# A change to a kernel

A Trainium2 kernel in raw Bass. Each change is traced through the code before it is run; then its result is given, and at the end why.

## The inputs

From the reference program:

~~~python
D_MODEL = 1024
BATCH = 1
SEQ = 512
DEPTH = 1
DEC_BATCH = 1
DEC_SEQ = 64
PAST_LEN = 512
CHUNK = 64
N_META = 16
QBLOCK = 128
EPS = 1e-6
D_SSM = 2 * D_MODEL
SSM_HEAD_DIM = 64
SSM_HEADS = D_SSM // SSM_HEAD_DIM
SSM_GROUPS = 8
SSM_HPG = SSM_HEADS // SSM_GROUPS
D_STATE = 128
CONV_W = 4
D_CONV = D_SSM + 2 * SSM_GROUPS * D_STATE
ATTN_HEADS = 16
ATTN_HEAD_DIM = 64
D_ATTN = ATTN_HEADS * ATTN_HEAD_DIM
D_FF = 2816
OFF_XBC = D_SSM
OFF_DT = OFF_XBC + D_CONV
OFF_Q = OFF_DT + SSM_HEADS
OFF_K = OFF_Q + D_ATTN
OFF_V = OFF_K + D_ATTN
OFF_F = OFF_V + D_ATTN
OFF_GS = OFF_F + ATTN_HEADS
OFF_GA = OFF_GS + D_MODEL
D_IN_PROJ = OFF_GA + D_MODEL
kernel_name = 'fox_ssd_gated_hybrid_stream'
~~~

The reference program's inputs, by name, type and shape:

~~~text
x_prompt: float32 [1, 512, 1024]
x_sample: float32 [1, 64, 1024]
cache_k: float32 [1, 1, 512, 16, 64]
cache_v: float32 [1, 1, 512, 16, 64]
cache_logf: float32 [1, 1, 512, 16]
state_ssm: float32 [1, 1, 32, 64, 128]
state_conv: float32 [1, 1, 3, 4096]
meta_tokens: float32 [16, 1024]
norm_ffn1: float32 [1, 1024]
ffn1_w_in: float32 [1, 1024, 5632]
ffn1_w_out: float32 [1, 2816, 1024]
norm_mix: float32 [1, 1024]
w_in: float32 [1, 1024, 11312]
conv_w: float32 [1, 4, 4096]
conv_b: float32 [1, 4096]
dt_bias: float32 [1, 32]
a_log: float32 [1, 32]
d_skip: float32 [1, 32]
f_bias: float32 [1, 16]
ssm_norm: float32 [1, 2048]
w_br_ssm: float32 [1, 2048, 1024]
w_br_attn: float32 [1, 1024, 1024]
w_out: float32 [1, 1024, 1024]
norm_ffn2: float32 [1, 1024]
ffn2_w_in: float32 [1, 1024, 5632]
ffn2_w_out: float32 [1, 2816, 1024]
norm_final: float32 [1024]
~~~

## The kernel

This version passes the check below. Parts that the changes do not touch are left out, as marked.

~~~python
from contextlib import ExitStack, contextmanager
import concourse.bass as bass
from concourse import mybir
F32 = mybir.dt.float32
F32R = mybir.dt.float32r
BF16 = mybir.dt.bfloat16
ALU = mybir.AluOpType
ACT = mybir.ActivationFunctionType
AX = mybir.AxisListType
P = 128
D = 1024
SAMPLE = 64
META = 16
SEQ = 512
PROMPT = META + SEQ
TOK = SAMPLE + PROMPT
PAST = 512
KT = D // P
FF = 2816
HEADS = 16
HD = 64
SSM_HEADS = 32
# ... lines 23 to 38 left out
TILES = 5
ROWS = [128, 128, 128, 128, TOK - 512]
HALF = TOK // 2
BANK = 512
PC_CONVW, PC_CONVB, PC_NORM, PC_SSMN, PC_STATE, PC_END = 0, 128, 160, 192, 208, 304
NORM_FFN1, NORM_MIX, NORM_FFN2, NORM_FINAL = range(4)
# ... lines 45 to 48 left out
CHUNKS = [(0, 64), (64, 128), (128, 256), (256, 384), (384, 512), (512, TOK)]
# ... lines 50 to 59 left out
    def up(self, k=1):
        self.n += k
        return self()
@contextmanager
def looped(eng, iters, counts, pers):
    base = [c.n for c in counts]
    with eng.Fori(0, iters) as i:
        for c, p in zip(counts, pers):
            c.i, c.per = i, p
        yield i
        moved = [c.n - b for c, b in zip(counts, base)]
        assert moved == list(pers), (moved, list(pers))
    for c, b, p in zip(counts, base, pers):
        c.i, c.per, c.n = None, 0, b + p * iters
# ... lines 74 to 82 left out
PRIMED = 2
MID = ["z", "x", "bc", "z", "x", "bc", "v", "q0", "q1", "k"]
# ... lines 85 to 87 left out
MID_SLOT = [1, 0] * (len(MID) // 2)
# ... lines 89 to 98 left out
    for step in steps:
# ... lines 100 to 105 left out
    for step in steps:
# ... lines 107 to 118 left out
    return tuple(step for step in steps if step[0] is not None)
def first_pieces(ahead, within=lambda n, t: ()):
    conv = {(1, 1): some(conv_steps(0, 0, ahead, SPREAD)),
            (2, 0): some(conv_steps(0, 0, ahead, NEXT) + conv_steps(0, 1, ahead, SPREAD)),
            (2, 1): some(conv_steps(0, 1, ahead, NEXT) + conv_steps(0, 2, ahead, SPREAD))}
    order = []
    for piece in pieces([0, 1, 2], ahead):
        n, t = piece[1:3]
        inner = tuple(sorted(within(n, t) + conv.get((n, t), ()), key=lambda x: x[0]))
        order.append(piece[:4] + (inner,))
    return with_splits(order)
def ssd_window(duos, g):
    before = {6: [("rows", 1, 0)] * (g == 0)}
# ... lines 132 to 148 left out
    for at, piece in enumerate(pieces(duos)):
# ... lines 150 to 163 left out
    at = [step[1:3] for step in order].index((0, 2))
    return [("rows", 0, 1)] + order[:at] + [("cache",)] + order[at:]
def gates_window():
    order, half = [], 0
    for at, piece in enumerate(pieces(range(DUOS, DUOS + GATE_DUOS))):
# ... lines 169 to 182 left out
        if at == 6:
            order.append(("stage", 0))
# ... lines 185 to 191 stand in the diff
def shared(n, c):
# ... lines 193 to 204 left out
    before = PAST if t == 0 else t * P - SAMPLE
# ... lines 206 to 208 left out
def fox_ssd_hybrid_kernel(nc, x_prompt, x_sample, cache_k, cache_v, cache_logf, state_ssm, state_conv,
# ... lines 210 to 215 left out
    with ctx:
        def sb(name, shape, dt=F32, scope=ctx):
            return scope.enter_context(nc.sbuf_tensor(name, shape, dt))
        def sem(name):
            return ctx.enter_context(nc.semaphore(name))
# ... lines 221 to 223 left out
        acs_rows = nc.dram_tensor("acs_rows", [SSM_HEADS, TOK], F32).ap()
        bias0_rows = nc.dram_tensor("bias0_rows", [HEADS, 2, PAST + P], F32).ap()
        biasp_rows = nc.dram_tensor("biasp_rows", [HEADS, PROMPT], F32).ap()
        raw = sb("raw", [P, 2, KT, 256])
        wh = sb("wh", [P, 2, KT, 256], F32R)
        wl = sb("wl", [P, 2, KT, 256], F32R)
        xah = sb("xah", [P, KT, TOK], F32R)
        xal = sb("xal", [P, KT, TOK], F32R)
        ident = sb("ident", [P, P])
        ones = sb("ones", [P, P])
# ... lines 234 to 236 left out
        par = sb("par", [P, PC_END])
        parh = sb("parh", [P, PC_NORM])
        dsk = sb("dsk", [P, SSM_HEADS])
# ... lines 240 to 246 stand in the diff
            return ps[0:rows, b * BANK + at:b * BANK + at + n]
        def halves(b, rows=P, half=HALF):
# ... lines 249 to 255 left out
        FFN_BUFFERS = {"h": ([P, KT], F32), "xbh": ([P, KT], F32R), "xbl": ([P, KT], F32R),
                       "act": ([P], F32), "full": ([P, 2], F32), "rs": ([P], F32), "ss": ([P], F32)}
# ... lines 258 to 267 stand in the diff
            tsteps = sb("tsteps", [48, TOK], F32, s)
            tsum = sb("tsum", [48, TOK], F32, s)
            tdec = sb("tdec", [32, TOK], F32, s)
            tstack = sb("tstack", [P, TOK], F32, s)
            tcm = sb("tcm", [16, SAMPLE + META], F32, s)
            tcs = sb("tcs", [16, PAST + SAMPLE + META], F32, s)
            nb0 = sb("nb0", [16, 2, PAST + P], F32, s)
            nbp = sb("nbp", [16, PROMPT], F32, s)
            clf = sb("clf", [P, 4, 16], F32, s)
            lft = sb("lft", [P, TILES, 64], F32, s)
            one16 = sb("one16", [16, PAST], F32, s)
        with ExitStack() as s:
            qz = sb("qz", [P, 4, TOK], F32, s)
# ... lines 281 to 284 left out
            xp = sb("xp", [P, 4, CW], F32, s)
# ... lines 286 to 297 stand in the diff
                xd = sb("xd", [P, 2, 256], F32, g)
# ... lines 299 to 313 left out
            with ExitStack() as g:
                bias = sb("bias", [P, 2, PAST + P + PROMPT], F32, g)
# ... lines 316 to 322 left out
                mx = sb("mx", [P, 4], F32, g)
# ... lines 324 to 329 stand in the diff
            ytok = gates[:, 0:9, :].rearrange("p a b -> p (a b)")[:, 0:TILES * D].rearrange(
                "p (t c) -> p t c", t=TILES)
        x_in = sem("x_in")
        par_in, consts, par_T, par_ready = sem("par_in"), sem("consts"), sem("par_T"), sem("par_ready")
        raw_ready = [sem("raw_ready0"), sem("raw_ready1")]
        hi_ready, split_done, key_split = sem("hi_ready"), sem("split_done"), sem("key_split")
        cleared = sem("cleared")
        lin_out, act_free, dve_free = sem("lin_out"), sem("act_free"), sem("dve_free")
        gated, full_ready, xhi_ready, x_ready = sem("gated"), sem("full_ready"), sem("xhi_ready"), sem("x_ready")
# ... lines 339 to 344 stand in the diff
        heads_left, ssd_left = sem("heads_left"), sem("ssd_left")
        z_used, hist_ready = sem("z_used"), sem("hist_ready")
        tap0_ready, taps_done, tanh_ready, cv_done = sem("tap0_ready"), sem("taps_done"), sem("tanh_ready"), sem("cv_done")
        brow_in, sraw_in, sraw_T, sini_ready = sem("brow_in"), sem("sraw_in"), sem("sraw_T"), sem("sini_ready")
        dec_ready, cst_T, cst_ready, cst_out = sem("dec_ready"), sem("cst_T"), sem("cst_ready"), sem("cst_out")
        xb_T, xb_ready, cb_ready, cbm_ready = sem("xb_T"), sem("xb_ready"), sem("cb_ready"), sem("cbm_ready")
# ... lines 351 to 369 left out
        def state_rows(s, g):
            return s[0, 0].rearrange("(g h) p n -> g (h p) n", h=4)[bass.ds(g, 1)].rearrange(
                "g (j q) n -> q (g j) n", q=P)
# ... lines 373 to 379 stand in the diff
        def _(sp):
            st = Stream()
            def load(slot, parts):
                sp.wait_ge(split_done, st.duo(PRIMED - 1))
                for dst, src in parts:
                    sp.dma_start(dst, src).then_inc(raw_ready[slot], 16)
# ... lines 386 to 444 left out
            def mid(now, steps):
                for step in flat(steps):
# ... lines 447 to 490 left out
                    elif kind == "half" and g in (10, 20):
                        hh = g // 10 + 1
                        sp.wait_ge(s_free, i * JOBS + (PRIMED + 5 * (hh - 1)))
                        load_bias(i, hh)
                    elif kind == "leave":
                        sp.wait_ge(oT_ready, i * 2 + (PRIMED + 2))
                        sp.dma_start(oa_spill[bass.ds(i * 2, 2)].rearrange("j p t -> p j t"), oT[:, :, :]).then_inc(oT_out, 16)
                        sp.wait_ge(k_out, i * 64 + 64)
                        sp.wait_ge(v_out, i * 64 + 64)
                        sp.wait_ge(oT_out, i * 16 + 16)
# ... lines 501 to 507 stand in the diff
            mid(3, LAST_STEPS)
# ... lines 509 to 523 left out
        def _(pool):
            chain = Count()
            def link(ins):
                ins.then_inc(gch, 1)
                pool.wait_ge(gch, chain.up())
# ... lines 529 to 551 left out
            for c0, _ in CHUNKS:
                pool.memset(scanm[0:32, c0:c0 + 1], 0.0)
# ... lines 554 to 561 stand in the diff
                             (tcol[0:32, 1:2], a_log.rearrange("o h -> h o"))):
                pool.dma_start(dst, src).then_inc(t_in, 16)
            pool.memset(one16[:, :], 1.0)
            pool.memset(tcol[0:32, 2:3], 1.0)
            link(pool.memset(tcol[32:48, 2:3], -1.0))
# ... lines 567 to 586 stand in the diff
                    hparts.up()
# ... lines 588 to 600 left out
            def mid(now, steps):
                for step in flat(steps):
# ... lines 603 to 608 stand in the diff
                            pool.wait_ge(yg_ready, now * 10 + (PRIMED + 5))
                        m, b = ROWS[t], (g + t) % 2
                        pool.wait_ge(act_free, freed(i, step[1], t))
                        settle()
                        link(pool.tensor_scalar(zt[0:m, b, :], zt[0:m, b, :], 1.0, None, ALU.add))
# ... lines 614 to 619 stand in the diff
                        hist = par[:, PC_STATE:PC_STATE + 96].rearrange("p (r t) -> p t r", r=3)
                        pool.memset(xp[:, :, CS_ + SAMPLE:CP_], 0.0)
                        pool.tensor_copy(xp[:, 0:2, 0:3], hist[:, bass.ds(i * 4 + 2 * g, 2), :])
                        pool.tensor_copy(xp[:, 2:3, 0:3], hist[:, bass.ds(i * 2 + (16 + g), 1), :])
                        pool.tensor_copy(xp[:, 3:4, 0:3], hist[:, bass.ds(i * 2 + (24 + g), 1), :]).then_inc(hist_ready, 1)
                    elif kind == "s1":
# ... lines 626 to 631 left out
                        for dst, src in ((xd, tokt[0:m, t, bass.ds(hs + 32, 4)]), (xdd, tokt[0:m, t, bass.ds(hs + 64, 4)]),
                                         (xsk, dsk[0:m, bass.ds(hs, 4)])):
                            last = pool.tensor_tensor(dst[0:m, b, :].rearrange("p (h c) -> p h c", h=4), xv,
# ... lines 635 to 640 left out
                    elif kind == "stage":
                        pool.wait_ge(heads_left, 4 + g)
# ... lines 643 to 645 left out
                        for c0, c1 in KEPT:
                            pool.dma_start(G2["h"][:, k0:k1, to:to + c1 - c0], oa_spill[k0:k1, :, c0:c1].rearrange("j p t -> p j t"))\
# ... lines 648 to 653 stand in the diff
            n = X_MIX + KT
            for src, t0 in ((os_spill, 0), (os_spill, KT)):
                with looped(pool, 4, [], []) as i:
                    for b in range(2):
                        pool.wait_ge(x_ready, i * 2 + (n + b - 1))
# ... lines 659 to 672 left out
        def _(act):
# ... lines 674 to 678 left out
            def link(ins):
                ins.then_inc(ach, 1)
                act.wait_ge(ach, chain.up())
# ... lines 682 to 700 left out
            def root(b):
                act.wait_ge(ss_summed, roots.up())
                act.activation(in_quarters(G["rs"][:, :]), spare(b, half), ACT.Sqrt, scale=1.0 / D, bias=epsb[:, 0:1])\
                    .then_inc(root_ready, 1)
            def upper_g(dst, m, which, src):
                act.activation(dst[:, m, 0:2 * half], src, ACT.Copy, scale=par[:, PC_NORM + KT * which + m:PC_NORM + KT * which + m + 1])\
                    .then_inc(xhi_ready, 1)
            def ffn(slots, hh, b, last=False):
# ... lines 709 to 715 left out
                for t0, nt in THIRDS:
# ... lines 717 to 744 left out
                    else:
                        for n, s in enumerate(slots * 2):
# ... lines 747 to 749 left out
                            for u in range(2):
# ... lines 751 to 756 stand in the diff
            for dst, src in (
# ... lines 758 to 772 left out
            act.activation(par[:, :], bank(3, PC_END), ACT.Copy).then_inc(par_ready, 1)
            act.wait_ge(par_ready, 1)
            act.mul(parh[:, :], par[:, 0:PC_NORM], 0.5).then_inc(par_ready, 1)
            for f in range(KT):
                act.wait_ge(lin_out, f + 1)
                upper_g(xah, f, NORM_FFN1, bank(4 + 2 * (f % 2), TOK))
# ... lines 779 to 790 stand in the diff
            act.wait_ge(t_in, 64)
            act.wait_ge(lin_out, st.out.up())
# ... lines 793 to 811 stand in the diff
                    t = k % 5
                    m, nb = ROWS[t], key_blocks(t)
# ... lines 814 to 827 left out
            def mid(now, steps):
                for step in flat(steps):
# ... lines 830 to 834 left out
                    elif kind == "lin":
                        i = now + step[3]
                        k, t, n, g = MID[g], step[2], g, g // 3
                        b, m = lin_bank(n, t), ROWS[t]
# ... lines 839 to 852 stand in the diff
                            act.activation(xp[:, j, CP_:CP_ + HALF - SAMPLE], bank(b, HALF - SAMPLE, at=SAMPLE), ACT.Copy)
                            act.activation(xp[:, j, CP_ + HALF - SAMPLE:CW], bank(b + 1, HALF), ACT.Copy).then_inc(act_free, 1)
                        elif k == "v":
                            act.activation(vt[0:m, t, :], bank(b, 256, m), ACT.Copy).then_inc(act_free, 1)
# ... lines 857 to 860 left out
                        elif k == "gate":
# ... lines 862 to 864 left out
                            act.activation(out[:, HALF - META:], bank(b + 1, HALF), ACT.Tanh, scale=0.5).then_inc(act_free, 1)
                        else:
                            act.activation(in_halves(kT[:, t, :]), halves(b), ACT.Copy).then_inc(act_free, 1)
# ... lines 868 to 873 stand in the diff
                        act.wait_ge(s_ready, i * 10 + (PRIMED + 5 * g))
                        act.activation(sini[:, :], bank(6, 256), ACT.Copy).then_inc(sini_ready, 1)
# ... lines 876 to 878 left out
                        act.activation(dec[:, :, 4], brow[:, :, TOK - 1], ACT.Exp).then_inc(dec_ready, 1)
# ... lines 880 to 997 left out
        def _(dve):
# ... lines 999 to 1003 left out
            def link(ins):
                ins.then_inc(dch, 1)
                dve.wait_ge(dch, chain.up())
# ... lines 1007 to 1010 left out
            def x_lower(dst, k, src, hi):
                dve.wait_ge(xhi_ready, xhi.up())
                dve.tensor_tensor(dst[:, bass.ds(k, 1), 0:2 * half], src, hi[:, bass.ds(k, 1), 0:2 * half].bitcast(F32), ALU.subtract)\
                    .then_inc(x_ready, 1)
            def lower_g(dst, hi, m, which):
                dve.wait_ge(xhi_ready, xhi.up())
                dve.scalar_tensor_tensor(out=dst[:, m, 0:2 * half], in0=G["h"][:, m, :],
                                         scalar=par[:, PC_NORM + KT * which + m:PC_NORM + KT * which + m + 1],
                                         in1=hi[:, m, 0:2 * half].bitcast(F32), op0=ALU.mult, op1=ALU.subtract).then_inc(x_ready, 1)
# ... lines 1020 to 1025 left out
                ins = dve.tensor_tensor(G["ss"][:, :], G["ss"][:, :], G["full"][:, m % 2, :], ALU.add)
# ... lines 1027 to 1030 left out
            def inverse():
                dve.wait_ge(root_ready, roots.up())
                dve.reciprocal(G["rs"][:, :], G["rs"][:, :]).then_inc(rs_ready, 1)
                dve.wait_ge(rs_ready, roots())
# ... lines 1035 to 1042 left out
            def ffn(slots, hh, hl, last=False):
# ... lines 1044 to 1048 left out
                    link(dve.tensor_tensor(in_halves(G["full"][:, n, :]), halves(4 * n + 2, half=half), rs, ALU.mult))
                    dve.wait_ge(gated, hid.up())
                    dve.tensor_tensor(G["full"][:, n, :], G["full"][:, n, :], G["act"][:, :], ALU.mult).then_inc(full_ready, 1)
# ... lines 1052 to 1058 left out
                for t0, nt in THIRDS:
# ... lines 1060 to 1079 left out
                    for n, s in enumerate(slots * 2):
                        if not (last and n == 3):
                            next_split(1 - s)
                        for u in range(2):
# ... lines 1084 to 1090 stand in the diff
            G = F1
            split(0)
            dve.wait_ge(par_ready, 1)
            for m in range(KT):
# ... lines 1095 to 1143 stand in the diff
                return ap.rearrange("p (h c) -> p h c", h=4)
            def stage(i, n):
                k = n - 2
                if k >= 0:
                    hh, t = k // 5, k % 5
# ... lines 1149 to 1153 left out
                if n < JOBS:
                    hh, t = n // 5, n % 5
# ... lines 1156 to 1161 left out
                    dve.sem_inc(met, 1)
                    dve.tensor_tensor_reduce(out=scores(t), in0=bank(4, w, m, at=BANK - before), in1=bs, scale=1.0, scalar=LEAST,
                                             op0=ALU.add, op1=ALU.min, accum_out=mx[0:m, n % 4:n % 4 + 1]).then_inc(s_free, 1)
            def mid(now, steps):
                for step in flat(steps):
# ... lines 1167 to 1172 stand in the diff
                            hparts.up()
                        else:
# ... lines 1175 to 1286 left out
            G = G2
# ... lines 1288 to 1336 left out
        def _(pe):
# ... lines 1338 to 1345 left out
            def unit(slot, j, xh, xl, nk, b, before_last=None, between=lambda at: None, tiles_after=None):
                for k in range(nk):
                    if tiles_after is not None:
                        pe.wait_ge(x_ready, tiles_after + k + 1)
                    if before_last is not None and k == nk - 1:
                        before_last()
                    for w, x in ((wh, xh), (wh, xl), (wl, xh)):
                        for a in range(2):
                            ins = pe.matmul(bank(b + a, half), w[:, slot, k, j * P:(j + 1) * P], x[:, k, a * half:(a + 1) * half],
                                            start=(k == 0 and w is wh and x is xh), stop=(k == nk - 1 and w is wl))
                        if k == nk - 1 and w is wl:
# ... lines 1357 to 1371 stand in the diff
                for a in range(4):
                    ins = pe.matmul(bank(b + a, half // 2, at=half), ones[:, :], G["ss"][:, a * half // 2:(a + 1) * half // 2],
                                    start=True, stop=True)
                ins.then_inc(ss_summed, 1)
# ... lines 1376 to 1408 left out
            def turn(out, in_):
                k = in_.shape[0]
                return pe.transpose(out, in_, ident[0:k, 0:k])
            G = F1
# ... lines 1413 to 1424 left out
            def opening(at):
                if at % 3 == 2 and at // 3 + 2 < KT:
                    feature_tile(at // 3 + 2)
                if at == 3 * KT - 1:
                    pe.wait_ge(act_free, KT)
            feature_tile(0)
            feature_tile(1)
# ... lines 1432 to 1453 stand in the diff
                pe.wait_ge(pt_ready, i * JOBS + (k + 1))
# ... lines 1455 to 1503 left out
            def mid(i, steps):
                for step in steps:
# ... lines 1506 to 1508 left out
                    elif kind == "lin":
                        n, t = step[1], step[2]
                        def between(now, within=step[4]):
                            mid(i, [inner for at, inner in within if at == now])
                        k, b = MID[n], lin_bank(n, t)
                        if t == 0:
                            duo_split()
# ... lines 1516 to 1531 stand in the diff
                        turn(bank(6, P), sraw[:, 0, :])
                        turn(bank(6, P, at=P), sraw[:, 1, :]).then_inc(sraw_T, 1)
                    elif kind == "cst":
                        pe.wait_ge(act_free, conv_in(i, g, 3))
# ... lines 1536 to 1632 left out
            pe.wait_ge(ss_ready, roots.up())
            for t in range(TILES):
                m = DENSE_ROWS[t]
# ... lines 1636 to 1642 stand in the diff
                    pe.wait_ge(fin_ready, f - 3)
# ... lines 1644 to 1669 left out
~~~

## The check

Each version is built for the chip and then run in the instruction-level simulator with its race detector on. The run must end, and the outputs must be finite and agree with the reference within bounds. A version can fail by a data race, a semaphore race, a deadlock, NaN or inf, wrong values, a read of memory that it has not written, or a refusal by the build. The simulator fills memory that was never written with NaN and refuses most reads of bytes that still belong to an earlier tile.

## Change 1, to the kernel above

~~~diff
--- before.py
+++ after.py
@@ -185,7 +185,13 @@
         order.append(piece[:4] + (tuple(inner),))
     assert half == 2 * STAGES
     return with_splits(order)
-FIRST_STEPS = [("rows", 0, 0)] + first_pieces(0)
+OPENING = {(0, 0): ((20, ("rsrow",)),),
+           (0, 1): ((2, ("norm", 0)), (4, ("t1",)), (10, ("norm", 1)), (16, ("norm", 2))),
+           (0, 2): ((2, ("norm", 3)), (12, ("norm", 4)), (20, ("t1a",))),
+           (0, 3): ((2, ("norm", 5)), (10, ("t2",)), (12, ("clf",)), (14, ("norm", 6)), (20, ("t2a",))),
+           (0, 4): ((2, ("norm", 7)), (10, ("norm", 8)), (12, ("t3",))),
+           (1, 0): ((12, ("t4",)),)}
+FIRST_STEPS = [("rows", 0, 0)] + first_pieces(0, lambda n, t: OPENING.get((n, t), ()))
 SSD_STEPS = ssd_window([3, 4, 5], 0) + ssd_window([6, 7, 8, 9], 1)
 LOOP_STEPS = SSD_STEPS + heads_window()
 LAST_STEPS = SSD_STEPS + gates_window()
@@ -240,7 +246,7 @@
         tokt = sb("tokt", [P, TILES, P])
         scanm = sb("scanm", [48, TOK])
         epsb = sb("epsb", [P, 1])
-        rcol = sb("rcol", [P, 8])
+        rcol = sb("rcol", [P, 16])
         ps = ctx.enter_context(nc.psum_tensor("ps", [P, 8 * BANK], F32))
         passed, met = sem("passed"), sem("met")
         def bank(b, n, rows=P, at=0):
@@ -258,10 +264,11 @@
         def ffn_buffers(scope, tag, names, tok):
             return {n: sb(n + tag, FFN_BUFFERS[n][0] + [tok], FFN_BUFFERS[n][1], scope) for n in names}
         with ExitStack() as s:
-            F1 = ffn_buffers(s, "1", ("h", "xbh", "xbl", "act", "full", "rs", "ss"), TOK)
+            F1 = ffn_buffers(s, "1", ("h", "rs", "full", "xbh", "xbl", "act", "ss"), TOK)
             xin = sb("xin", [P, TILES, D], F32, s)
             prow = sb("prow", [P, 3, P], F32, s)
         with ExitStack() as s:
+            sb("t_behind_h", [P, KT + 3, TOK], F32, s)
             tcol = sb("tcol", [48, 8], F32, s)
             tx = sb("tx", [48, TOK], F32, s)
             tb = sb("tb", [48, TOK], F32, s)
@@ -286,12 +293,12 @@
             cvt = sb("cvt", [P, 2, CO], F32, s)
             th = sb("th", [P, CO], F32, s)
             brow = sb("brow", [P, 4, TOK], F32, s)
-            zs = sb("zs", [P, 2, TILES, 256], F32, s)
+            dec = sb("dec", [P, 4, TILES], F32, s)
+            sini = sb("sini", [P, 256], F32, s)
             zt = sb("zt", [P, 2, 256], F32, s)
             zr = sb("zr", [P, 2, 256], F32, s)
-            sini = sb("sini", [P, 256], F32, s)
+            zs = sb("zs", [P, 2, TILES, 256], F32, s)
             sraw = sb("sraw", [P, 2, P], F32, s)
-            dec = sb("dec", [P, 4, TILES], F32, s)
             cv = sb("cv", [P, 4, TOK], F32, s)
             with ExitStack() as g:
                 xbt = sb("xbt", [P, 2, 384], F32, g)
@@ -324,6 +331,10 @@
                 rsum = sb("rsum", [P, 4], F32, g)
                 rinv = sb("rinv", [P, 4], F32, g)
         with ExitStack() as s:
+            sb("x_behind_z", [P, 19516], F32, s)
+            xuh = sb("xuh", [P, KT, TOK], F32R, s)
+            xul = sb("xul", [P, KT, TOK], F32R, s)
+        with ExitStack() as s:
             G2 = ffn_buffers(s, "2", ("xbh", "full", "act", "rs"), DENSE)
             gates = sb("gates", [P, 2 * KT, DENSE], F32, s)
             G2.update(ffn_buffers(s, "2", ("h", "xbl", "ss"), DENSE))
@@ -339,6 +350,7 @@
         sq_ready, sq_used, ss_ready, ss_summed = sem("sq_ready"), sem("sq_used"), sem("ss_ready"), sem("ss_summed")
         root_ready, rs_ready, a_ready, sc_ready = sem("root_ready"), sem("rs_ready"), sem("a_ready"), sem("sc_ready")
         hi_part = sem("hi_part")
+        rsb_T, rsb_ready, odd_ready = sem("rsb_T"), sem("rsb_ready"), sem("odd_ready")
         h_out, h_back = sem("h_out"), sem("h_back")
         dch, ach, gch = sem("dch"), sem("ach"), sem("gch")
         t_pool, t_dve, t_act, t_pe, t_in, t_out = (sem("t_" + n) for n in ("pool", "dve", "act", "pe", "in", "out"))
@@ -373,7 +385,7 @@
         def scores(t):
             before, n = score_span(t)
             return p0[:, 0:n] if t == 0 else pp[0:ROWS[t], t % 2, SAMPLE:SAMPLE + n]
-        X_MIX = KT + FF // P + KT
+        X_MIX = KT + FF // P + 2 * KT
         SPLITS_MIX = FF // P + 3 * 4 + 2
         block = ctx.enter_context(nc.Block())
         @block.sync
@@ -501,7 +513,17 @@
                         sp.sem_inc(heads_left, 1)
             for n in range(3):
                 load_mid(0, n)
-            sp.wait_ge(heads_left, 1)
+            sp.wait_ge(t_dve, 4)
+            sp.dma_start(acs_rows, tsum[0:32, :]).then_inc(t_out, 16)
+            sp.dma_start(bias0_rows, nb0[:, :, :]).then_inc(t_out, 16)
+            sp.dma_start(biasp_rows, nbp[:, :]).then_inc(t_out, 16)
+            sp.wait_ge(t_act, 4)
+            sp.dma_start(logf_sample[0, 0], lft[0:64, 0, 32:48]).then_inc(t_out, 16)
+            sp.dma_start(logf_prompt[0, 0, 0:64], lft[64:128, 0, 32:48]).then_inc(t_out, 16)
+            sp.dma_start(logf_prompt[0, 0, 64:448].rearrange("(t p) h -> p t h", p=P), lft[:, 1:4, 32:48]).then_inc(t_out, 16)
+            sp.dma_start(logf_prompt[0, 0, 448:528], lft[0:80, 4, 32:48]).then_inc(t_out, 16)
+            sp.wait_ge(t_out, 16 * 7)
+            sp.sem_inc(heads_left, 1)
             mid(0, FIRST_STEPS)
             with looped(sp, 3, st.all(), MID_PER[:3] + [0, 0, 0]) as i:
                 mid(i, LOOP_STEPS)
@@ -554,8 +576,6 @@
             pool.memset(scanm[32:48, 64:65], 0.0).then_inc(consts, 1)
             pool.wait_ge(dve_free, PRIMED + 3 * KT)
             pool.dma_start(h_spill, F1["h"][:, :, :].rearrange("p k t -> p (k t)")).then_inc(h_out, 16)
-            pool.wait_ge(h_out, 16)
-            pool.wait_ge(x_ready, X_MIX)
             for dst, src in ((clf[:, :, :], cache_logf[0, 0].rearrange("(a p) h -> p a h", p=P)),
                              (tcol[0:32, 0:1], dt_bias.rearrange("o h -> h o")),
                              (tcol[32:48, 0:1], f_bias.rearrange("o h -> h o")),
@@ -567,20 +587,6 @@
             pool.memset(tcol[:, 3:4], -1.0)
             pool.memset(nb0[:, 1, 0:PAST + SAMPLE], -NEG)
             pool.memset(nb0[:, 0, PAST + SAMPLE + META:], -NEG).then_inc(t_pool, 1)
-            pool.wait_ge(t_dve, 4)
-            pool.dma_start(acs_rows, tsum[0:32, :]).then_inc(t_out, 16)
-            pool.dma_start(bias0_rows, nb0[:, :, :]).then_inc(t_out, 16)
-            pool.dma_start(biasp_rows, nbp[:, :]).then_inc(t_out, 16)
-            pool.wait_ge(t_act, 4)
-            pool.dma_start(logf_sample[0, 0], lft[0:64, 0, 32:48]).then_inc(t_out, 16)
-            pool.dma_start(logf_prompt[0, 0, 0:64], lft[64:128, 0, 32:48]).then_inc(t_out, 16)
-            pool.dma_start(logf_prompt[0, 0, 64:448].rearrange("(t p) h -> p t h", p=P), lft[:, 1:4, 32:48]).then_inc(t_out, 16)
-            pool.dma_start(logf_prompt[0, 0, 448:528], lft[0:80, 4, 32:48]).then_inc(t_out, 16)
-            pool.wait_ge(t_out, 16 * 7)
-            for hh in range(4):
-                r = HD * (1 - hh % 2)
-                link(pool.memset(qz[r:r + HD, hh, :], 0.0))
-            pool.sem_inc(heads_left, 1)
             nsplit, hparts = Count(SPLITS_MIX), Count()
             def split_quarter(slot, c, cols, other):
                 if c < 3:
@@ -603,6 +609,12 @@
                     i, kind, g = now, step[0], step[1] if len(step) > 1 else 0
                     if kind == "split":
                         split_quarter(1 - MID_SLOT[g], step[2], split_cols(g), shared(g, step[2]))
+                    if kind == "norm":
+                        if g < KT and g % 2:
+                            pool.wait_ge(rsb_ready, 1)
+                            if g >= 2:
+                                pool.wait_ge(x_ready, X_MIX - KT + g - 1)
+                            pool.tensor_tensor(F1["full"][:, 1, :], F1["h"][:, g, :], F1["rs"][:, :], ALU.mult).then_inc(odd_ready, 1)
                     if kind == "lin" and MID[g] == "z":
                         i, t, g = now + step[3], step[2], g // 3
                         if t == 0 and step[3]:
@@ -614,6 +626,8 @@
                         pool.tensor_tensor(zs[0:m, g, t, :], zt[0:m, b, :], zr[0:m, b, :], ALU.mult).then_inc(z_used, 1)
                     elif kind == "lin" and MID[g] == "x" and step[2] == 0:
                         i, g = now + step[3], g // 3
+                        if steps is FIRST_STEPS:
+                            pool.wait_ge(heads_left, 1)
                         pool.wait_ge(taps_done, i * 8 + (PRIMED + 4 * g))
                         pool.wait_ge(cst_T, i * 2 + (PRIMED + g))
                         settle()
@@ -648,6 +662,9 @@
                                 .then_inc(stage_in[g], 16)
                             to += c1 - c0
             mid(0, FIRST_STEPS)
+            pool.wait_ge(h_out, 16)
+            pool.wait_ge(x_ready, X_MIX)
+            link(pool.memset(qz[:, :, :], 0.0))
             with looped(pool, 3, [chain, nsplit, hparts], [2 * TILES, 10, 30]) as i:
                 mid(i, LOOP_STEPS)
             mid(3, LAST_STEPS)
@@ -751,6 +768,8 @@
                                 st.out.up()
                                 m = 2 * n + u
                                 act.wait_ge(dve_free, PRIMED + st.dve(2 * KT + m + 1))
+                                if not last:
+                                    upper_g(xuh, m, NORM_MIX, G["h"][:, m, :])
                                 square(m)
                         st.dve.up(3 * KT)
             G = F1
@@ -779,12 +798,6 @@
                 act.activation(G["h"][:, f, :], bank(4 + 2 * (f % 2), TOK), ACT.Copy).then_inc(act_free, 1)
             act.wait_ge(act_free, KT)
             ffn((0, 1), F1["xbh"], 0)
-            root(4)
-            act.wait_ge(x_ready, KT + FF // P)
-            with looped(act, KT // 2, [scaled], [2]) as i:
-                for b in range(2):
-                    act.wait_ge(sc_ready, scaled.up())
-                    act.activation(xah[:, bass.ds(i * 2 + b, 1), :], G["full"][:, b:b + 1, :], ACT.Copy).then_inc(xhi_ready, 1)
             split(1, st.out())
             st.duo.up()
             act.wait_ge(t_pool, 1)
@@ -793,19 +806,9 @@
             act.activation(in_halves(tx[:, :]), halves(0, 48), ACT.Copy).then_inc(act_free, 1)
             st.act.up()
             act.activation(tcol[0:32, 4:5], tcol[0:32, 1:2], ACT.Exp).then_inc(t_act, 1)
-            act.wait_ge(t_dve, 1)
-            link(act.activation(tb[:, :], tb[:, :], ACT.Exp))
-            act.activation(tb[:, :], tb[:, :], ACT.Ln, bias=ones[0:48, 0:1]).then_inc(t_act, 1)
-            act.wait_ge(t_dve, 2)
-            act.activation(tdec[:, :], tdec[:, :], ACT.Exp)
-            act.activation(tstack[96:128, :], tsum[0:32, :], ACT.Exp).then_inc(t_act, 1)
-            act.wait_ge(t_pe, 2)
-            tk = bank(6, TILES * P).rearrange("p (t c) -> p t c", t=TILES)
-            act.activation(tokt[:, 0:4, :], tk[:, 0:4, :], ACT.Copy)
-            act.activation(tokt[0:80, 4, :], tk[0:80, 4, :], ACT.Copy)
-            lt = bank(4, TILES * 64).rearrange("p (t c) -> p t c", t=TILES)
-            act.activation(lft[:, 0:4, 0:48], lt[:, 0:4, 0:48], ACT.Copy)
-            act.activation(lft[0:80, 4, 0:48], lt[0:80, 4, 0:48], ACT.Copy).then_inc(t_act, 1)
+            act.wait_ge(ss_summed, roots.up())
+            act.activation(rcol[:, 0:4], bank(7, 4, at=504), ACT.Sqrt, scale=1.0 / D, bias=epsb[:, 0:1])
+            act.activation(rcol[0:80, 4:5], bank(7, 1, 80, at=508), ACT.Sqrt, scale=1.0 / D, bias=epsb[0:80, 0:1]).then_inc(root_ready, 1)
             def stage(i, n):
                 k = n - 1
                 if 0 <= k < JOBS:
@@ -839,14 +842,19 @@
                         act.wait_ge(lin_out, st.out.up())
                         if k == "z":
                             zb = (g + t) % 2
-                            if steps is FIRST_STEPS and t == 0:
-                                act.wait_ge(heads_left, 1)
                             act.wait_ge(z_used, i * 10 + (PRIMED + 5 * g + t - 1))
-                            act.activation(zt[0:m, zb, :], bank(b, 256, m), ACT.Tanh, scale=0.5)
-                            act.activation(zr[0:m, zb, :], bank(b, 256, m), ACT.Copy).then_inc(act_free, 1)
+                            if steps is FIRST_STEPS:
+                                act.wait_ge(rs_ready, roots())
+                                act.activation(zt[0:m, zb, :], bank(b, 256, m), ACT.Tanh, scale=rcol[0:m, 8 + t:9 + t])
+                                act.activation(zr[0:m, zb, :], bank(b, 256, m), ACT.Copy, scale=rcol[0:m, t:t + 1]).then_inc(act_free, 1)
+                            else:
+                                act.activation(zt[0:m, zb, :], bank(b, 256, m), ACT.Tanh, scale=0.5)
+                                act.activation(zr[0:m, zb, :], bank(b, 256, m), ACT.Copy).then_inc(act_free, 1)
                         elif k in ("x", "bc"):
                             j = t + (2 if k == "bc" else 0)
                             if j == 0:
+                                if steps is FIRST_STEPS:
+                                    act.wait_ge(heads_left, 1)
                                 act.wait_ge(taps_done, i * 8 + (PRIMED + 4 * g))
                                 act.wait_ge(cst_T, i * 2 + (PRIMED + g))
                             act.activation(xp[:, j, CS_:CS_ + SAMPLE], bank(b, SAMPLE), ACT.Copy)
@@ -868,6 +876,28 @@
                         st.act.up()
                         if t == OUTS[k] - 1:
                             st.duo.up()
+                    elif kind == "rsrow":
+                        act.wait_ge(rsb_T, 1)
+                        act.activation(F1["rs"][:, :], bank(4, TOK), ACT.Copy).then_inc(rsb_ready, 1)
+                    elif kind == "norm" and g < KT:
+                        act.wait_ge(odd_ready if g % 2 else sc_ready, g // 2 + 1)
+                        upper_g(xah, g, NORM_MIX, F1["full"][:, g % 2, :])
+                    elif kind == "t1a":
+                        act.wait_ge(t_dve, 1)
+                        link(act.activation(tb[:, :], tb[:, :], ACT.Exp))
+                        act.activation(tb[:, :], tb[:, :], ACT.Ln, bias=ones[0:48, 0:1]).then_inc(t_act, 1)
+                    elif kind == "t2a":
+                        act.wait_ge(t_dve, 2)
+                        act.activation(tdec[:, :], tdec[:, :], ACT.Exp)
+                        act.activation(tstack[96:128, :], tsum[0:32, :], ACT.Exp).then_inc(t_act, 1)
+                    elif kind == "t4":
+                        act.wait_ge(t_pe, 2)
+                        tk = bank(6, TILES * P).rearrange("p (t c) -> p t c", t=TILES)
+                        act.activation(tokt[:, 0:4, :], tk[:, 0:4, :], ACT.Copy)
+                        act.activation(tokt[0:80, 4, :], tk[0:80, 4, :], ACT.Copy)
+                        lt = bank(4, TILES * 64).rearrange("p (t c) -> p t c", t=TILES)
+                        act.activation(lft[:, 0:4, 0:48], lt[:, 0:4, 0:48], ACT.Copy)
+                        act.activation(lft[0:80, 4, 0:48], lt[0:80, 4, 0:48], ACT.Copy).then_inc(t_act, 1)
                     elif kind == "prep":
                         act.wait_ge(sraw_T, i * 2 + (PRIMED + g + 1))
                         act.wait_ge(yo_ready, i * 10 + (PRIMED + 5 * g))
@@ -1084,7 +1114,12 @@
                             m = 2 * n + u
                             add_to_h(m, 2 * (m % 4), True)
                             if m:
+                                if not last:
+                                    lower_g(xul, xuh, m - 1, NORM_MIX)
                                 gather(m - 1)
+                    if not last:
+                        dve.wait_ge(dve_free, st.dve(PRIMED))
+                        lower_g(xul, xuh, KT - 1, NORM_MIX)
                     gather(KT - 1)
             roots, hid, squares, hparts = Count(), Count(), Count(), Count()
             dve.wait_ge(consts, 2)
@@ -1095,49 +1130,14 @@
                 dve.wait_ge(act_free, m + 1)
                 lower_g(xal, xah, m, NORM_FFN1)
             ffn((0, 1), F1["xbh"], F1["xbl"])
-            inverse()
-            def scaled(i, k):
-                dve.scalar_tensor_tensor(out=G["full"][:, k % 2, :], in0=G["h"][:, bass.ds(i * 2 + k, 1), :].rearrange("p o t -> p (o t)"),
-                                         scalar=par[:, bass.ds(i * 2 + (PC_NORM + KT * NORM_MIX + k), 1)],
-                                         in1=G["rs"][:, :], op0=ALU.mult, op1=ALU.mult).then_inc(sc_ready, 1)
-            scaled(0, 0)
-            scaled(0, 1)
-            with looped(dve, KT // 2 - 1, [xhi], [2]) as i:
-                for b in range(2):
-                    x_lower(xal, i * 2 + b, G["full"][:, b:b + 1, :], xah)
-                    dve.wait_ge(x_ready, xhi())
-                    scaled(i, b + 2)
-            x_lower(xal, KT - 2, G["full"][:, 0:1, :], xah)
-            x_lower(xal, KT - 1, G["full"][:, 1:2, :], xah)
             split(1)
             st.duo.up()
             st.out.up()
-            dve.wait_ge(act_free, KT + 1)
-            link(dve.tensor_scalar(tx[:, :], tx[:, :], tcol[:, 0:1], tcol[:, 2:3], ALU.add, ALU.mult))
-            dve.scalar_tensor_tensor(out=tb[:, :], in0=tx[:, :], scalar=-1.0, in1=tx[:, :], op0=ALU.mult, op1=ALU.min)\
-                .then_inc(t_dve, 1)
-            dve.wait_ge(t_act, 2)
-            dve.tensor_scalar(tcol[0:32, 3:4], tcol[0:32, 4:5], -1.0, None, ALU.mult)
-            link(dve.scalar_tensor_tensor(out=tx[:, :], in0=tx[:, :], scalar=0.0, in1=tb[:, :], op0=ALU.max, op1=ALU.add))
-            link(dve.tensor_scalar(tsteps[:, :], tx[:, :], tcol[:, 3:4], None, ALU.mult))
-            link(dve.tensor_tensor_scan(tsum[:, :], scanm[:, :], tsteps[:, :], 0.0, ALU.mult, ALU.add))
-            for n, (c0, c1) in enumerate(CHUNKS):
-                last = dve.tensor_scalar(tdec[:, c0:c1], tsum[0:32, c0:c1], -1.0, tsum[0:32, c1 - 1:c1], ALU.mult, ALU.add)
-            last.then_inc(t_dve, 1)
-            dve.tensor_copy(tstack[0:32, :], tsum[0:32, :])
-            dve.tensor_copy(tstack[32:64, :], tx[0:32, :])
-            dve.wait_ge(t_act, 3)
-            dve.memset(tstack[96:128, SAMPLE:P], 0.0)
-            dve.tensor_tensor(tstack[64:96, :], tdec[:, :], tx[0:32, :], ALU.mult).then_inc(t_dve, 1)
-            link(dve.tensor_copy(tcm[:, :], tsum[32:48, 0:SAMPLE + META]))
-            dve.wait_ge(t_pe, 1)
-            link(dve.tensor_tensor_scan(tcs[:, 0:PAST], one16[:, :], bank(5, PAST, 16), tcm[:, SAMPLE + META - 1:SAMPLE + META],
-                                        ALU.mult, ALU.add))
-            dve.tensor_scalar(tcs[:, PAST:PAST + SAMPLE], tcm[:, 0:SAMPLE], tcs[:, PAST - 1:PAST], None, ALU.add)
-            link(dve.tensor_copy(tcs[:, PAST + SAMPLE:], tcm[:, SAMPLE:]))
-            dve.tensor_copy(nb0[:, 0, 0:PAST + SAMPLE + META], tcs[:, :])
-            dve.tensor_copy(nb0[:, 1, PAST + SAMPLE:], tsum[32:48, SAMPLE:P])
-            dve.tensor_copy(nbp[:, :], tsum[32:48, SAMPLE:]).then_inc(t_dve, 1)
+            dve.wait_ge(root_ready, roots.up())
+            dve.reciprocal(rcol[:, 0:4], rcol[:, 0:4])
+            link(dve.reciprocal(rcol[0:80, 4:5], rcol[0:80, 4:5]))
+            dve.tensor_scalar(rcol[:, 8:12], rcol[:, 0:4], 0.5, None, ALU.mult)
+            dve.tensor_scalar(rcol[0:80, 12:13], rcol[0:80, 4:5], 0.5, None, ALU.mult).then_inc(rs_ready, 1)
             def heads4(ap, m):
                 return ap.unsqueeze(2).to_broadcast([m, 4, HD])
             def by_head(ap):
@@ -1167,6 +1167,49 @@
                     i, kind, g = now, step[0], step[1] if len(step) > 1 else 0
                     if kind == "half" and g % 2 == 0:
                         stage(i, g // 2)
+                    elif kind == "norm":
+                        if g < KT and g % 2 == 0:
+                            dve.wait_ge(rsb_ready, 1)
+                            if g >= 2:
+                                dve.wait_ge(x_ready, X_MIX - KT + g - 1)
+                            dve.tensor_tensor(F1["full"][:, 0, :], F1["h"][:, g, :], F1["rs"][:, :], ALU.mult).then_inc(sc_ready, 1)
+                        if g:
+                            k = g - 1
+                            dve.wait_ge(xhi_ready, xhi.up())
+                            dve.scalar_tensor_tensor(out=xal[:, k, :], in0=F1["full"][:, k % 2, :],
+                                                     scalar=par[:, PC_NORM + KT * NORM_MIX + k:PC_NORM + KT * NORM_MIX + k + 1],
+                                                     in1=xah[:, k, :].bitcast(F32), op0=ALU.mult, op1=ALU.subtract).then_inc(x_ready, 1)
+                    elif kind == "t1":
+                        dve.wait_ge(act_free, KT + 1)
+                        dve.wait_ge(rsb_ready, 1)
+                        link(dve.tensor_tensor(tx[:, :], tx[:, :], F1["rs"][0:48, :], ALU.mult))
+                        link(dve.tensor_scalar(tx[:, :], tx[:, :], tcol[:, 0:1], tcol[:, 2:3], ALU.add, ALU.mult))
+                        dve.scalar_tensor_tensor(out=tb[:, :], in0=tx[:, :], scalar=-1.0, in1=tx[:, :], op0=ALU.mult, op1=ALU.min)\
+                            .then_inc(t_dve, 1)
+                    elif kind == "t2":
+                        dve.wait_ge(t_act, 2)
+                        dve.tensor_scalar(tcol[0:32, 3:4], tcol[0:32, 4:5], -1.0, None, ALU.mult)
+                        link(dve.scalar_tensor_tensor(out=tx[:, :], in0=tx[:, :], scalar=0.0, in1=tb[:, :], op0=ALU.max, op1=ALU.add))
+                        link(dve.tensor_scalar(tsteps[:, :], tx[:, :], tcol[:, 3:4], None, ALU.mult))
+                        link(dve.tensor_tensor_scan(tsum[:, :], scanm[:, :], tsteps[:, :], 0.0, ALU.mult, ALU.add))
+                        for n, (c0, c1) in enumerate(CHUNKS):
+                            ins = dve.tensor_scalar(tdec[:, c0:c1], tsum[0:32, c0:c1], -1.0, tsum[0:32, c1 - 1:c1], ALU.mult, ALU.add)
+                        ins.then_inc(t_dve, 1)
+                    elif kind == "t3":
+                        dve.tensor_copy(tstack[0:32, :], tsum[0:32, :])
+                        dve.tensor_copy(tstack[32:64, :], tx[0:32, :])
+                        dve.wait_ge(t_act, 3)
+                        dve.memset(tstack[96:128, SAMPLE:P], 0.0)
+                        dve.tensor_tensor(tstack[64:96, :], tdec[:, :], tx[0:32, :], ALU.mult).then_inc(t_dve, 1)
+                        link(dve.tensor_copy(tcm[:, :], tsum[32:48, 0:SAMPLE + META]))
+                        dve.wait_ge(t_pe, 1)
+                        link(dve.tensor_tensor_scan(tcs[:, 0:PAST], one16[:, :], bank(5, PAST, 16), tcm[:, SAMPLE + META - 1:SAMPLE + META],
+                                                    ALU.mult, ALU.add))
+                        dve.tensor_scalar(tcs[:, PAST:PAST + SAMPLE], tcm[:, 0:SAMPLE], tcs[:, PAST - 1:PAST], None, ALU.add)
+                        link(dve.tensor_copy(tcs[:, PAST + SAMPLE:], tcm[:, SAMPLE:]))
+                        dve.tensor_copy(nb0[:, 0, 0:PAST + SAMPLE + META], tcs[:, :])
+                        dve.tensor_copy(nb0[:, 1, PAST + SAMPLE:], tsum[32:48, SAMPLE:P])
+                        dve.tensor_copy(nbp[:, :], tsum[32:48, SAMPLE:]).then_inc(t_dve, 1)
                     elif kind == "split":
                         c, s = step[2], 1 - MID_SLOT[g]
                         if c < 3:
@@ -1357,15 +1400,15 @@
                             ins.then_inc(lin_out, 1)
                         between(3 * k + (w is wl) + (x is xl or w is wl))
                 st.out.up()
-            def token_tile(slot, t, b, between):
+            def token_tile(slot, t, b, between, xh, xl):
                 m = ROWS[t]
                 for k in range(KT):
-                    for w, x in ((wh, xah), (wh, xal), (wl, xah)):
+                    for w, x in ((wh, xh), (wh, xl), (wl, xh)):
                         ins = pe.matmul(bank(b, 256, m), x[:, k, t * P:t * P + m], w[:, slot, k, :],
-                                        start=(k == 0 and w is wh and x is xah), stop=(k == KT - 1 and w is wl))
+                                        start=(k == 0 and w is wh and x is xh), stop=(k == KT - 1 and w is wl))
                         if k == KT - 1 and w is wl:
                             ins.then_inc(lin_out, 1)
-                        between(3 * k + (w is wl) + (x is xal or w is wl))
+                        between(3 * k + (w is wl) + (x is xl or w is wl))
                 st.out.up()
             def sum_squares(b):
                 pe.wait_ge(ss_ready, roots.up())
@@ -1432,22 +1475,17 @@
             pe.wait_ge(par_ready, 1)
             xr.up(KT)
             ffn((0, 1), xah, xal, F1["xbh"], F1["xbl"], (1, 0, 11, 0), opening)
-            sum_squares(4)
             xr.up(KT)
             duo_split()
-            unit(0, 0, xah, xal, KT, 0, tiles_after=xr() - KT)
-            pe.wait_ge(t_in, 16 * 4)
-            for a in range(4):
-                ins = turn(bank(5, P, 16, at=a * P), clf[:, a, :])
-            ins.then_inc(t_pe, 1)
-            pe.wait_ge(t_dve, 3)
-            pe.wait_ge(t_act, 3)
+            pe.wait_ge(dve_free, st.dve(PRIMED - 3))
+            unit(0, 0, xuh, xul, KT, 0, tiles_after=xr() - KT)
+            st.act.up()
+            pe.wait_ge(ss_ready, roots.up())
             for t in range(TILES):
                 m = ROWS[t]
-                turn(bank(6, P, m, at=t * P), tstack[:, t * P:t * P + m])
-                ins = turn(bank(4, 48, m, at=64 * t), tsteps[:, t * P:t * P + m])
-            ins.then_inc(t_pe, 1)
-            st.act.up()
+                ins = pe.matmul(bank(7, 1, m, at=504 + t), F1["ss"][:, t * P:t * P + m], ones[:, 0:1], start=True, stop=True)
+            ins.then_inc(ss_summed, 1)
+            xr.up(KT)
             def give(i, k):
                 hh, t = k // 5, k % 5
                 m, nb = ROWS[t], key_blocks(t)
@@ -1516,16 +1554,39 @@
                             if k == "k":
                                 pe.wait_ge(key_split, i + 1)
                         if n == 0 and t == 0:
-                            pe.wait_ge(act_free, st.act(-1 if step[3] else 0))
-                            pe.wait_ge(t_act, 4)
+                            pe.wait_ge(act_free, st.act(-1))
                         else:
                             pe.wait_ge(act_free, st.act(-1))
                         st.act.up()
                         if k in ("z", "v"):
-                            token_tile(MID_SLOT[n], t, b, between)
+                            now_x = (xuh, xul) if steps is FIRST_STEPS else (xah, xal)
+                            token_tile(MID_SLOT[n], t, b, between, *now_x)
                         else:
-                            unit(MID_SLOT[n], t, xah, xal, KT, b, between=between)
+                            fresh = xr() - KT if steps is FIRST_STEPS and n == 1 and t == 0 else None
+                            unit(MID_SLOT[n], t, xah, xal, KT, b, between=between, tiles_after=fresh)
+                    elif kind == "rsrow":
+                        pe.wait_ge(rs_ready, roots())
+                        for t in range(TILES):
+                            m = ROWS[t]
+                            ins = pe.matmul(bank(4, m, at=t * P), rcol[0:m, t:t + 1].to_broadcast([m, P]), ident[0:m, 0:m],
+                                            start=True, stop=True)
+                        ins.then_inc(rsb_T, 1)
+                    elif kind == "clf":
+                        pe.wait_ge(t_in, 16 * 4)
+                        pe.wait_ge(rsb_ready, 1)
+                        for a in range(4):
+                            ins = turn(bank(5, P, 16, at=a * P), clf[:, a, :])
+                        ins.then_inc(t_pe, 1)
+                    elif kind == "t4":
+                        pe.wait_ge(t_dve, 3)
+                        pe.wait_ge(t_act, 3)
+                        for t in range(TILES):
+                            m = ROWS[t]
+                            turn(bank(6, P, m, at=t * P), tstack[:, t * P:t * P + m])
+                            ins = turn(bank(4, 48, m, at=64 * t), tsteps[:, t * P:t * P + m])
+                        ins.then_inc(t_pe, 1)
                     elif kind == "prep":
+                        pe.wait_ge(t_act, 4)
                         pe.wait_ge(oT_ready, i * 2 + PRIMED)
                         pe.wait_ge(sto_ready, i * 2 + (PRIMED + g))
                         pe.wait_ge(sraw_in, i * 32 + 16 * (g + 1))
@@ -1636,7 +1697,7 @@
                 ins = pe.matmul(bank(7, 1, m, at=504 + t), G["ss"][:, t * P:t * P + m], ones[:, 0:1], start=True, stop=True)
             ins.then_inc(ss_summed, 1)
             for f in range(KT):
-                pe.wait_ge(sc_ready, KT + f + 1)
+                pe.wait_ge(sc_ready, KT // 2 + f + 1)
                 if f == 3:
                     pe.wait_ge(root_ready, roots())
                 if f >= 4:
~~~

### Trace

**1. Hunks in order.**
- OPENING adds inner steps rsrow, norm 0–8, t1, t1a, clf, t2, t2a, t3, t4 to FIRST_STEPS.
- rcol grows to 16 columns.
- F1 order becomes h, rs, full, xbh, xbl, act, ss. The t buffers move behind `t_behind_h`. dec, sini and zs are reordered. xuh and xul are placed behind 19516 floats.
- Semaphores rsb_T, rsb_ready, odd_ready appear. X_MIX becomes 8+22+16=46.
- SP takes over the seven t_out DMAs and `heads_left`.
- Pool loses the h_out and X_MIX waits before the t loads, gains odd norms, and clears qz later.
- ACT writes xuh, takes roots into rcol, scales z, and gets the t steps.
- DVE writes xul, does even norms and all xal lowers, and gets t1–t3.
- PE runs dt and z on xuh/xul, sums squares into bank 7, and runs rsrow (banks 4–5), clf (5), t4 (6–7, 4). The first act_free wait changes, and the final sc_ready base becomes 4.

**2. Layout.** A TOK row is 592·4=2368 bytes. h, rs and full take 11 rows, 26048 bytes, exactly `KT + 3` rows. From the scope base, xbh is 26048–44992, xbl ends at 63936, act at 66304, ss at 68672, xin at 89152, prow at 90688. The t buffers total 27744 bytes (tcol 32, six rows 14208, tcm 320, tcs 2368, nb0 5120, nbp 2112, clf 256, lft 1280, one16 2048), so they span 26048–53792. They cover only xbh and xbl. xuh spans 78080–97024 and xul ends at 115968.

**3. Do the earlier t loads hit live xbh?** Pool keeps `pool.wait_ge(dve_free, PRIMED + 3 * KT)`. That is DVE's last read of FFN output, which follows PE's last matmul on xbh/xbl. ACT's tx write follows t_pool. The removed h_out wait protected h, which no t buffer covers now.

**4. Does xuh overwrite live xin or prow?** xin was transposed into h, and prow went through par_T. Both precede the third stage, where ACT waits for dve_free of tile m. Closed.

**5. xuh and xul counts.** ACT writes xuh m after h m. DVE lowers m-1 after waiting xhi_ready, which orders h and xuh; the last is lowered after its loop. x_ready goes 8, 30, 38. PE's dt unit has xr=38 and waits 31..38. Then `xr.up(KT)` gives 46, and the x unit at (1,0) waits 39..46.

**6. dt in banks 0 and 1.** Bank pair 0/1 was last read by `add_to_h(4, 0)`, the fifth of eight. `st.dve(PRIMED - 3)` asks for exactly five. Closed.

**7. Roots.** PE waits ss_ready, then writes bank 7 columns 504–508. DVE has finished bank 7 by then. ACT reads after ss_summed=2, DVE after root_ready=2; rcol[:,0:4] and column 4 are linked before being halved into 8..12. Rows 80–127 of column 4 are never written, and every reader uses m=80 for t=4. ACT is strict FIFO per the Trainium skill's TensorE page, so the increment on its second root covers the first.

**8. rsrow.** The stationary is rcol broadcast [m,128] and the moving operand is ident[m,m], giving r[token] on all 128 partitions. Outputs start at 0,128,256,384 in bank 4 and 512 in bank 5; none crosses a bank. `start=True` clears bits, not data (PSUM page), so neighbours survive. ACT copies after rsb_T. clf waits rsb_ready before writing bank 5, and PE's t4 comes later, so bank 4 is free too.

**9. Norm chain.** Even g uses full[0] on DVE, odd g full[1] on Pool. norm 0: sc_ready 1, ACT writes xah 0, DVE at norm 1 waits xhi and makes x_ready 39. norm 2 waits 38+1=39, norm 3 on Pool waits 40, norm 7 waits 44. norm 8 lowers k=7, making 46. In each case the slot's previous reader, ACT as well as DVE's lower, is complete. Even g gives sc_ready 1..4 and odd gives odd_ready 1..4, matching `g // 2 + 1`.

**10. t chain for a cycle.** t1 makes t_dve 1, after act_free 9 and rsb_ready; t1a makes t_act 2; t2 makes t_dve 2; t2a makes t_act 3; t3 needs t_pe 1 from clf at (0,3) and makes t_dve 4; t4 needs t_dve 3 and makes t_pe 2, then t_act 4. Pool norm 7 sits behind z tile 3, whose act_free needs t2a, which needs t2; DVE reaches t2 without norm 7. Acyclic.

**11. SP.** Three duos are loaded before SP blocks on t_dve 4 and t_act 4. Up to (1,0) the splits need at most duo 2. ACT's x tile waits heads_left in the lin body, and its t4 is an inner step of the same piece. `flat` is left out; inner steps must come first there. PE runs inner steps inside the tile and ACT evacuates at its end, which suits that order.

**12. Early z writes.** If zs ends at 78064, zt starts at 63728, over F1 act and ss. zt and zr wait `rs_ready`, after the squares were summed. zs needs zt. sraw and cv would then fall on xuh; sraw is loaded after heads_left, which follows t4 and thus all z tiles, and cv after the x tile. The full offset sum cannot be formed.

**13. z values.** Tanh scale is r/2 and Copy scale is r, per token row, equal to normalising first. dt is multiplied by rs[0:48] before the bias. par NORM_MIX is already inside xuh. Sound.

**14. xp and qz over h and full.** xp writes by ACT and Pool wait heads_left, after t_dve 4, which follows norm 8 on DVE. h_spill may still read h then; xp lies behind qz and left-out buffers, so its offset is unseen. qz is cleared after h_out and x_ready 46. ACT's q copies come after loop z tiles, whose z_used follows Pool's linked memset.

**15. First z tile bank.** The wait was `st.act(0)` plus t_act 4 and is now `st.act(-1)`, which does not cover ACT's dt copy out of banks 0 and 1. Does z tile 0 use bank 0 or 1? `lin_bank` is left out. If so, it would be a race. In the loop the same piece already waits -1 after a k unit. This stays open.

**16. Final part.** DVE now makes 4 sc_ready in the opening, so `KT // 2 + f + 1` fits. Any left-out user of sc_ready cannot be checked.

**17. Weighing.** No printed line gives a fault. The riskiest new access is z tile 0's PSUM bank against the dt copy, which the printed lines do not settle. The riskiest one that closes is zt over F1 ss, by `act.wait_ge(rs_ready, roots())`. A pass is forecast, with a data race the likeliest alternative.

Verdict before the run: it passes the check (chance of passing: 66 in 100).

### Result

The version passed the check. It also gave the right result on a Trainium2 chip.

## Why change 1 passed

A near version deadlocked:

~~~text
DeadlockException: Deadlock detected!
simulate(): machine quiescent with 48 timeline(s) still parked — deadlock:
  core 0 I-1145: parked on SemWait { wait: SyncWait { sync_type: semaphore, id: 208, ant_name: Some("fin_ready"), wait_mode: sem_ge_imm, wait_value: Some(4), wait_reg: None }, receive_overhead_ns: 0 }
  core 0 I-16826: parked on SemWait { wait: SyncWait { sync_type: semaphore, id: 127, ant_name: Some("sc_ready"), wait_mode: sem_ge_imm, wait_value: Some(9), wait_reg: None }, receive_overhead_ns: 29 }
~~~

From that version to this one:

~~~diff
--- before.py
+++ after.py
@@ -1698,5 +1698,5 @@
             ins.then_inc(ss_summed, 1)
             for f in range(KT):
-                pe.wait_ge(sc_ready, KT + f + 1)
+                pe.wait_ge(sc_ready, KT // 2 + f + 1)
                 if f == 3:
                     pe.wait_ge(root_ready, roots())
~~~

The shared counter `sc_ready` is where the change could most easily have broken. The removed `scaled` ran eight times: twice directly, then two per trip over three trips. Each run did `.then_inc(sc_ready, 1)`. In the new opening, DVE raises `sc_ready` only for even `g` below `KT`, which is four times. Pool raises `odd_ready` for the four odd tiles. The final PE loop must therefore start from 4, and `pe.wait_ge(sc_ready, KT // 2 + f + 1)` asks for 5 at f = 0 and 12 at f = 7.

The near version kept `KT + f + 1`, so f = 0 asked for 9 and f = 7 for 16. Its message shows `sc_ready` parked at 9, which is exactly f = 0. PE then waits for a fifth final tile before it starts on the first. The other parked wait shown, `fin_ready` at 4, is on a counter that PE's own loop waits on from f = 4, so it probably counts work done behind PE's final tiles, which never came. The final ACT and DVE lines are not printed, so what keeps the fifth increment back is not shown, and the message names no engine.

The deciding rule comes from the code and the message: a threshold on a running semaphore that each increment raises by 1 must equal the increments made up to the one that it waits for, those of earlier phases included.

The trace in hindsight. The forecast was right. Step 16 reached the deciding count: "DVE now makes 4 sc_ready in the opening". It did not follow what the old base would do.

Step 12 is false in "zt starts at 63728, over F1 act and ss". Under its own assumption, `zt` spans 63728–65776 and `ss` starts at 66304, so `zt` meets the end of `xbl` and `act`. `zr`, at 65776–67824, reaches `ss`. Step 17 repeats the error with "zt over F1 ss".

Steps 11, 12, 14, 15 and 16 rest partly on left-out lines. The pass shows that the detector found no race in step 15's bank question; it does not reveal `lin_bank`.

To carry over. When a change moves part of a phase's increments to a new semaphore, recount the old semaphore's total and check every later wait that builds on it, including waits far from the moved code.
